# A change to a kernel

A Trainium2 kernel in raw Bass. Each change is traced through the code before it is run; then its result is given, and at the end why.

## The inputs

From the reference program:

~~~python
D_MODEL = 1024
BATCH = 1
SEQ = 256
DEPTH = 2
LRU_WIDTH = D_MODEL // 2
LRU_HEADS = 8
LRU_HEAD_DIM = LRU_WIDTH // LRU_HEADS
CONV_WIDTH = 4
LRU_C = 8.0
RWKV_WIDTH = D_MODEL // 2
RWKV_HEAD_DIM = 64
RWKV_HEADS = RWKV_WIDTH // RWKV_HEAD_DIM
DECAY_LORA = 64
AAA_LORA = 64
GATE_LORA = 128
RWKV_IN = 3 * RWKV_WIDTH + DECAY_LORA + AAA_LORA + GATE_LORA
EVEN_IN = 2 * LRU_WIDTH + RWKV_IN
GN_EPS = 64e-5
DIFF_HEAD_DIM = 64
DIFF_HEADS = D_MODEL // (2 * DIFF_HEAD_DIM)
DIFF_V_DIM = 2 * DIFF_HEAD_DIM
QKV_DIM = 2 * DIFF_HEADS * 2 * DIFF_HEAD_DIM + DIFF_HEADS * DIFF_V_DIM
ROPE_DIM = DIFF_HEAD_DIM // 4
ROPE_THETA = 500000.0
Q_BLOCK = 128
FFN_DIM = 2816
N_EXPERTS = 8
TOP_K = 2
EXPERT_DIM = 3584
RMS_EPS = 1e-6
F32 = jnp.float32
HEAD_DIM = 64
H_MLA = 8
H_MOBA = 8
MLA_WIDTH = H_MLA * HEAD_DIM
MOBA_WIDTH = H_MOBA * HEAD_DIM
D_MIX = MLA_WIDTH + MOBA_WIDTH
Q_LORA = 256
KV_LORA = 128
NOPE_DIM = 64
ROPE_DIM_2 = 32
V_DIM = HEAD_DIM
QK_DIM = NOPE_DIM + ROPE_DIM_2
def setup_inputs(seed=0):
    out = dict(first_inputs(seed))
    for name, value in second_inputs(seed + 1).items():
        if name != "x":
            out[name + "_2"] = value
    return out
def setup_inputs(seed=0):
    import zlib
    import numpy as np
    out = dict(_drawn_inputs(seed))
    spreads = {}
    factors = {'e_gate_a_b': 8.0,
     'e_gate_x_b': 8.0,
     'e_k_k': 5.003,
     'e_k_a': 2.867,
     'e_gn_w': 3.784,
     'e_gn_b': 3.861,
     'o_k_norm': 3.204,
     'o_lambda_q1': 2.719,
     'o_subln': 4.035,
     'norm_g_2': 8.0,
     'b_ada_2': 8.0,
     'mla_q_norm_g_2': 8.0,
     'mla_w_uq_2': 2.847,
     'mla_kv_norm_g_2': 8.0,
     'mla_q_g_2': 8.0,
     'mla_k_g_2': 8.0,
     'moba_q_g_2': 8.0,
     'moba_k_g_2': 8.0,
     'rel_bias_2': 4.944}
    for name, (base, spread) in spreads.items():
        noise = np.random.default_rng([zlib.crc32(name.encode()), seed]).standard_normal(out[name].shape)
        drawn = base * np.exp(spread * noise) if base else spread * noise
        out[name] = __import__('jax').numpy.asarray(drawn.astype(out[name].dtype))
    for name, factor in factors.items():
        out[name] = (out[name] * factor).astype(out[name].dtype)
    return out
~~~

## The kernel

This version passes the check below. Parts that the changes do not touch are left out, as marked.

~~~python
import math
from contextlib import ExitStack
import numpy as np
import concourse.bass as bass
from concourse import mybir
F32 = mybir.dt.float32
F32R = mybir.dt.float32r
I32 = mybir.dt.int32
U32 = mybir.dt.uint32
ALU = mybir.AluOpType
ACT = mybir.ActivationFunctionType
AX = mybir.AxisListType.X
P = 128
T = 256
TT = T // P
D = 1024
KD = D // P
BANK = 512
W = 512
NC4 = W // P
HALF = 64
# ... lines 22 to 25 left out
NE = 8
EF = 3584
E_CHUNKS = [1024, 1024, 1024, 512]
# ... lines 29 to 56 left out
    same = (j // HALF) == (t // HALF)
# ... lines 58 to 70 left out
        join = (j // (2 * s) == t // (2 * s)) & (j % (2 * s) >= s) & (t % (2 * s) < s)
# ... lines 72 to 82 left out
    at, where = 0, {}
# ... lines 84 to 88 left out
BIAS_ROW = 384
# ... lines 90 to 106 left out
        self.bank = []
        self.index = {}
    def add(self, name, who, bank=None):
        self.index[name] = len(self.by)
        self.bank.append(len(self.by) % 8 if bank is None else bank)
        self.by.append(who)
    def emptied_before(self, i):
        earlier = [j for j in range(i) if self.bank[j] == self.bank[i]]
# ... lines 115 to 118 left out
    def filled(self, name):
        return self.index[name] + 1
FFN_CHUNKS = [(0, FFN % BANK)] + [(FFN % BANK + c * BANK, BANK) for c in range(FFN // BANK)]
LEVELS = (2, 4, 8, 16, 32)
# ... lines 123 to 127 left out
def make_plan():
    plan = Plan()
    add = plan.add
# ... lines 131 to 138 left out
    for c in W_IN_ORDER:
# ... lines 140 to 144 left out
        elif c == W_IN_ORDER[3]:
            add("key_sum", "a")
            for u in range(2):
                add(("gate_g", u), "a")
            for u in range(2):
                add(("key_norm", u), "v")
# ... lines 151 to 188 stand in the diff
        add(("w_out", 0, m), "v", 2 + m)
    add(("w_out", 1, 0), "v", 4)
    norm("ffn", 0)
    add(("w_out", 1, 1), "v", 5)
    norm("ffn", 1)
    last = len(FFN_CHUNKS) - 1
# ... lines 195 to 314 left out
PLAN = make_plan()
# ... lines 316 to 318 left out
        self.index = {}
# ... lines 320 to 323 left out
        self.before = []
# ... lines 325 to 329 left out
        pair = self.ring[self.turn % len(self.ring)]
# ... lines 331 to 335 left out
    def add(self, name, dims, src, fill, split=True):
        self.index[name] = len(self.rows)
        self.rows.append((name, dims, src, fill if not split else None))
        if split:
            self.place_next()
            self.split.append(name)
            if fill is None:
                self.firsts += 1
            self.used[name] = ("fill", fill) if fill is not None else ("half", self.firsts)
# ... lines 345 to 418 left out
ZQ = HEAD0 + 512
ZV = ZQ + 1024
# ... lines 421 to 424 left out
    def __call__(self, instruction, to=None):
        sem = self.own if to is None else to
# ... lines 427 to 429 left out
    def twice(self, instruction, sem):
        self.made[sem.num] = self.made.get(sem.num, 0) + 2
        instruction.then_inc(sem, 2)
        self.eng.wait_ge(sem, self.made[sem.num])
# ... lines 434 to 436 left out
def build(nc, I, consts, buckets, out):
# ... lines 438 to 440 left out
    with ctx:
        def sb(name, shape, dt=F32):
            return ctx.enter_context(nc.sbuf_tensor(name, shape, dt))
        def sem(name):
            return ctx.enter_context(nc.semaphore(name))
        X = sb("X", [P, TT, D])
        xn_base = -(-nc.sbuf_base // 32) * 32
        XN = sb("XN", [P, TT, D])
        xt_base = -(-nc.sbuf_base // 32) * 32
        XT = sb("XT", [P, KD, T])
        YT = sb("YT", [P, KD, T])
# ... lines 452 to 462 left out
        bank = ctx.enter_context(nc.psum_tensor("bank", [P, 8 * BANK], F32))
        banks = [bank[:, i * BANK:(i + 1) * BANK] for i in range(8)]
        def R(at, n):
            assert at + n <= 25930
            return BIG[:, 12288 + at:12288 + at + n]
        def cst(name):
            at, n = WHERE[name]
            return CST[:, at:at + n]
        def prm(name, i=0):
            at = PARAM_AT[name] + i
            return PRM[:, at:at + 1]
# ... lines 474 to 479 left out
        filled = sem("bank_filled")
# ... lines 481 to 486 left out
        x_high = sem("x_high_ready")
# ... lines 488 to 511 left out
        lru_done = sem("lru_done")
# ... lines 513 to 523 left out
        decay_arg = sem("lru_decay_arg_ready")
        decay_ready = sem("lru_decay_ready")
        root_arg = sem("lru_root_arg_ready")
        root_ready = sem("lru_root_ready")
        shifted = sem("shifted_ready")
# ... lines 529 to 531 left out
        exps_ready = sem("decay_exps_ready")
        key_squares = sem("key_squares_ready")
        key_roots = sem("key_inverse_norms_ready")
# ... lines 535 to 540 stand in the diff
        gn_var = sem("group_variance_ready")
        gn_root = sem("group_root_ready")
        yT_ready = sem("mixer_result_ready")
# ... lines 544 to 583 left out
        def fill(pe, name):
            i = PLAN.index[name]
            before = PLAN.emptied_before(i)
            if before is not None:
                pe.wait_ge(emptied[before[0]], before[1])
            return banks[PLAN.bank[i]]
        def take(eng, name):
            eng.wait_ge(filled, PLAN.filled(name))
            return banks[PLAN.bank[PLAN.index[name]]]
        def wait_taken(eng, name):
            i = PLAN.index[name]
            who = PLAN.by[i]
            eng.wait_ge(emptied[who], sum(w == who for w in PLAN.by[:i + 1]))
# ... lines 597 to 601 left out
        def wait_used(eng, name):
            how, what = halves.used[name]
            if how == "fill":
                eng.wait_ge(filled, PLAN.filled(what))
# ... lines 606 to 612 left out
        def at_head(tt, h):
            return tt * 8 + h % 2 * 4 + h // 2
        def v3(ap, n):
            return ap.rearrange("p (a b) -> p a b", a=n)
        PS = v3(R(0, CT_RW * T), CT_RW)
        GG = v3(R(3584, 1024), 4)
        BON = v3(R(4608, 1024), 4)
        KB = v3(R(5632, 1024), 4)
        KT = v3(R(6656, 1024), 4)
        QR = R(7680, 2048).rearrange("p (c w t) -> p c w t", c=4, w=2)
        TMK = v3(R(9728, 1024), TT)
        TMT = v3(R(10752, 1024), TT)
        TMV = v3(R(11776, 1024), TT)
# ... lines 626 to 634 left out
        TWX = R(23600, 256)
# ... lines 636 to 638 left out
        LX = v3(YT[:, :, :].rearrange("p a b -> p (a b)")[:, 0:4 * (T + CONV - 1)], 4)
        XC, LG = BIAS[:, 0:4, :], BIAS[:, 4:8, :]
        GA, GX = XT[:, 0:4, :], XT[:, 4:8, :]
        T1, T2 = v3(R(17920, 1024), 4), v3(XN[:, 1, :], 4)
        B1T = v3(R(12800, 1024), 16)
        CB2 = v3(R(14848, 2048), 16)
# ... lines 645 to 651 stand in the diff
        ZVAL, OVAL = v3(R(0, 1024), TT), v3(R(1024, 1024), TT)
        SAN = R(3072, 512)
        OO = v3(R(6656, 1024), TT)
        GSQ = v3(R(9728, 1024), TT)
        DS = v3(R(6144, 256), 4)
        ROWB = R(23040, BIAS_ROW)
        BUCK = R(25500, BIAS_ROW)
        ROWS = R(3968, 2 * P)
        SIL = v3(R(18432, 1024), 2)
        HH = v3(R(19456, 1024), 2)
        E_SIL = v3(R(18432, 1024), 2)
# ... lines 663 to 666 left out
        def split_part(name, at, n, base=big_base):
# ... lines 668 to 681 left out
        XTH = v3(split_part("x_high", 0, 2048, xn_base), KD)
# ... lines 683 to 727 left out
        s_pl = small(16).rearrange("p (c k) -> p c k", c=4)
        s_mean = small(16)
        s_var = small(16)
# ... lines 731 to 742 left out
        s_relb = small(8)
# ... lines 744 to 818 left out
        def e_tile_used(eng, it, q):
# ... lines 820 to 824 left out
            else:
                eng.wait_ge(m_first, it * N_INNER + E_INNER.index((kind, c, j)) + 1)
        def e_load(sp, expert, q):
# ... lines 828 to 836 left out
            sp.dma_start(dst, src).then_inc(m_loaded[q % E_SLOTS], 16)
# ... lines 838 to 844 left out
        def expert_loads(sp):
            sp.wait_ge(low_ready, halves.split.index(("w_o", 1, 1)) + 1)
            for q in range(RAW):
                e_load(sp, 0, q)
            sp.wait_ge(filled, PLAN.filled(("w_o", 1, 1)))
# ... lines 850 to 864 left out
        def bc(a, axis, shape):
            return a.unsqueeze(axis).broadcast_to(shape)
        @block.sync
        def _(sp):
            sp.dma_start(X[:, :, :], I["x"][0].rearrange("(m p) d -> p m d", p=P)).then_inc(x_loaded, 16)
            sp.dma_start(CST[:, 0:P], consts[:, 0:P]).then_inc(ident_loaded, 16)
            for i, (name, dims, src, fill_after) in enumerate(halves.rows):
# ... lines 872 to 876 left out
                elif i >= RAW:
                    before = halves.rows[i - RAW]
                    if before[3] is not None:
                        sp.wait_ge(filled, PLAN.filled(before[3]))
                    else:
                        sp.wait_ge(low_ready, halves.split.index(before[0]) + 1)
                at = i % RAW * HALF_TILE
                dst = BIG[:, at:at + dims[0] * dims[1]].rearrange("p (k n) -> p k n", k=dims[0])
                sp.dma_start(dst, src).then_inc(raw_loaded[i % RAW], 16)
# ... lines 886 to 891 left out
        def _(pool):
# ... lines 893 to 914 left out
            for dst, src in loads:
                pool.dma_start(dst, src, allow_slow_non_contiguous=True).then_inc(small_loaded, 16)
# ... lines 917 to 921 left out
            for dst, name in ((GAW, "e_gate_a_w"), (GXW, "e_gate_x_w")):
                src = I[name][0].rearrange("(c h) i j -> h i c j", h=2)
# ... lines 924 to 929 stand in the diff
            pool.wait_ge(bias_saved, 16)
            pool.wait_ge(lru_done, 1)
            pool.dma_start(BIAS[:, :, :], bass.AP(scratch.tensor, 127, [[BIAS_ROW - 1, P], [P * BIAS_ROW, NE], [1, T]]))\
                .then_inc(bias_loaded, 16)
            inverse_root(1)
            def modulation_weights(first, end):
                for q in range(first, end):
# ... lines 937 to 939 left out
                    for h in range(2):
                        l, n0 = divmod(i * ADA_W + h * 1024, 3 * D)
                        src = I["w_ada_2"][l][k * P:(k + 1) * P, n0:n0 + 1024]
                        pool.dma_start(ADAW[q % ADA_SLOTS][:, h * 1024:(h + 1) * 1024], src)\
                            .then_inc(ada_loaded[q % ADA_SLOTS], 16)
            pool.wait_ge(filled, PLAN.filled(("Up", 0, 1)))
# ... lines 946 to 958 left out
        def _(pe):
            mm = nc.tensor.matmul
# ... lines 961 to 990 left out
            def by_token(name, tile, n, ready=None, between=None):
# ... lines 992 to 1046 left out
            def lru_gates():
                pe.wait_ge(lru_w_loaded, 16 * 4)
                pe.wait_ge(conv_ready, 1)
                for u in range(4):
                    w = (GAW, GXW)[u // 2]
                    b = fill(pe, ("lru_gate", u))
                    for j in range(2):
                        c = 2 * (u % 2) + j
                        last = mm(b[:, j * T:(j + 1) * T], w[:, c, :], XC[:, c, :], start=True, stop=True)
                    last.then_inc(filled, 1)
# ... lines 1057 to 1102 left out
            def rows_by_token(units):
                for u in units:
                    src = (KB, KT, PS[:, 8:12, :])[u // 2]
                    b = fill(pe, ("by_token", u))
                    for c in range(4):
                        last = nc.tensor.transpose(b[:, c * P:(c + 1) * P],
                                                   src[:, c, (u % 2) * P:(u % 2 + 1) * P], IDENT)
                    last.then_inc(filled, 1)
# ... lines 1111 to 1128 left out
            def head_blocks(name, tt, lhs, rhs, n):
                b = [fill(pe, (name, tt, q)) for q in range(2)]
                for c in range(4):
                    for q in range(2):
                        for k in range(2):
                            r, t = slice(HALF * q, HALF * q + HALF), slice(tt * P + HALF * k, tt * P + HALF * k + HALF)
                            last = mm(b[q][HALF * k:HALF * k + HALF, c * n:(c + 1) * n], lhs(r, c, t), rhs(r, c, t),
# ... lines 1136 to 1165 stand in the diff
                            for r in chunks:
# ... lines 1167 to 1174 stand in the diff
                    for h in range(8):
                        for r in chunks:
# ... lines 1177 to 1223 stand in the diff
                    w_out_banks[c] = [fill(pe, ("w_out", c, m)) for m in range(TT)]
                high, low = split_half(pe, ("w_out", c, j))
                for m in range(TT):
                    if m and between is not None:
                        between()
                    t = slice(m * P, (m + 1) * P)
                    for k in range(4):
                        x = 4 * j + k
                        signal = (filled if j else first_half_used if m else None) if k == 3 else None
                        three_passes(w_out_banks[c][m], XTH[:, x, t], high[:, k, :], XTL[:, x, t], low[:, k, :],
# ... lines 1234 to 1636 left out
        def _(v):
# ... lines 1638 to 1641 left out
            MUL, ADD, SUB = ALU.mult, ALU.add, ALU.subtract
# ... lines 1643 to 1651 left out
            def low(n=1):
                for g in range(lows[0], min(lows[0] + n, len(halves.split))):
                    whole = raw(v, halves.split[g])
                    n_ = whole.shape[1]
                    v.wait_ge(high_ready, g + 1)
                    high_at, low_at = halves.pairs[g]
                    V(tt_(WM[low_at][:, 0:n_], whole, WM[high_at][:, 0:n_].bitcast(F32), SUB), low_ready)
                    lows[0] = g + 1
# ... lines 1660 to 1753 left out
            def token_shift(c):
# ... lines 1755 to 1763 left out
                v.sem_inc(shifted, 1)
# ... lines 1765 to 1820 left out
            def lru_decay():
                wait_taken(v, ("lru_gate", 3))
                for c in range(4):
                    V(ts(T1[:, c, :], GA[:, c, :], s_l[5][:, c:c + 1], None, MUL), decay_arg if c == 3 else None)
            def lru_root_argument():
                v.wait_ge(decay_ready, 1)
                V(stt(T2, T1, 1.0, T2, ADD, MUL), root_arg)
            def lru_input():
                v.wait_ge(root_ready, 1)
                V(tt_(T2, T2, GX, MUL))
            def lru_scan(cs):
# ... lines 1832 to 1882 stand in the diff
                V(tt_(XTL[:, c:c + 4, :], YT[:, c:c + 4, :], XTH[:, c:c + 4, :].bitcast(F32), SUB), y_low)
            def parities(a):
                return a.rearrange("p (c q t) -> p q c t", q=2, t=HALF)
            def group_mean(m):
                wait_taken(v, ("O", 2 * m + 1, 1))
                V(tt_(OO[:, m, :], OO[:, m, :], OVAL[:, m, :], ADD))
                V(d.reduce_sum(s_mean[:, 8 * m:8 * m + 8], v3(OO[:, m, :], 8), AX))
                V(ts(s_mean[:, 8 * m:8 * m + 8], s_mean[:, 8 * m:8 * m + 8], 1.0 / 64, None, MUL))
            def group_centred(m):
                heads = v3(OO[:, m, :], 8)
                V(tt_(heads, heads, bc(s_mean[:, 8 * m:8 * m + 8], 2, [P, 8, 64]), SUB))
                V(tt_(GSQ[:, m, :], OO[:, m, :], OO[:, m, :], MUL))
            def group_variance(m):
                var = s_var[:, 8 * m:8 * m + 8]
                V(d.reduce_sum(var, v3(GSQ[:, m, :], 8), AX))
                V(ts(var, var, 1.0 / 64, 64e-5, MUL, ADD), gn_var)
            def group_scaled(m):
                var, heads = s_var[:, 8 * m:8 * m + 8], v3(OO[:, m, :], 8)
                v.wait_ge(gn_root, m + 1)
                V(d.reciprocal(var, var))
                V(tt_(heads, heads, bc(var, 2, [P, 8, 64]), MUL), gn_ready)
            def group_out(m):
                t = slice(m * P, (m + 1) * P)
                b = take(v, ("OT", m))
                v.wait_ge(bonus_shifted, 4)
                for c in range(4):
# ... lines 1909 to 1949 stand in the diff
            add_row(("w_out",), 0, 0)
            add_row(("w_out",), 0, 1)
            low()
            add_row(("w_out",), 1, 0)
            x_out(("ffn", "xT"), lambda i: prm("e_ln_ffn", i), units=(0, 1))
            add_row(("w_out",), 1, 1)
            low()
            x_out(("ffn", "xT"), lambda i: prm("e_ln_ffn", i), units=(2, 3))
# ... lines 1958 to 1976 left out
            def hidden_low(c):
                kt = FFN_CHUNKS[c][1] // P
                for m in range(TT):
                    b = take(v, ("hT", c, m))[:, 0:kt * P].rearrange("p (k s) -> p k s", s=P)
                    x_lows[0] += 1
                    v.wait_ge(x_high, x_lows[0])
# ... lines 1983 to 2392 left out
                def values_out(u):
                    at = 512 * (u < 4) + 2 * (u % 4) * 64
                    b = take(v, ("pair", l, "values", u))[:, 0:260].rearrange("p (m c w) -> p m c w", m=TT, c=2)
                    rcb = s_rcb4[:, u % 2]
                    V(d.reciprocal(rcb, b[:, :, :, 0]))
                    V(tt_(O2[:, :, at:at + P].rearrange("p m (c w) -> p m c w", c=2), b[:, :, :, 1:65],
                          bc(rcb, 3, [P, TT, 2, 64]), MUL), ev)
# ... lines 2400 to 2458 left out
        def _(act):
# ... lines 2460 to 2491 left out
            def root(n, ready, to, a):
                act.wait_ge(ready, n)
                A(f(a, a, ACT.Sqrt), to)
# ... lines 2495 to 2510 left out
            def sigmoids(name, to, biases):
                for u in range(4):
                    b = take(act, (name, u))
                    for j in range(2):
                        c = 2 * (u % 2) + j
                        A(f(to[u // 2][:, c, :], b[:, j * T:(j + 1) * T], ACT.Sigmoid, bias=prm(biases[u // 2], c)),
                          ea if j else None)
            def token_rows(u):
                A(f((TMK, TMT, TMV)[u // 2][:, u % 2, :], take(act, ("by_token", u)), ACT.Copy), ea)
# ... lines 2520 to 2528 left out
            act.wait_ge(shifted, 1)
# ... lines 2530 to 2542 left out
            act.wait_ge(shifted, 2)
# ... lines 2544 to 2547 left out
            A(f(s_kn, take(act, "key_sum")[:, 0:16], ACT.Sqrt), ea)
            for u in range(2):
                b = take(act, ("gate_g", u)).rearrange("p (c t) -> p c t", c=2)
                A(f(GG[:, 2 * u:2 * u + 2, :], b, ACT.Copy), ea)
            high()
            high()
            unshifted(4)
            high()
            for u in (2, 3):
# ... lines 2557 to 2602 stand in the diff
            high()
            act.wait_ge(y_low, 2)
            high()
            x_out(("ffn", "xT"), lambda i: prm("e_ln_ffn", i), units=(0, 1))
# ... lines 2607 to 2664 left out
            def exponentials(u):
                act.wait_ge(maxima, u + 1)
                if u >= 2:
                    act.wait_ge(filled, PLAN.filled(("diff", "weightsT", u - 2, 1)))
                for c in range(2):
                    for m in range(TT):
                        at0, w = (2 * (u % 2) + c) * BANK + m * P, (m + 1) * P
                        q = 32 * (u // 4) + 8 * m + 2 * (u % 4) + c
                        A(f(EE[:, u % 2, c, m * P:m * P + w], bank[:, at0:at0 + w], ACT.Exp,
                            bias=s_nm3[:, u % 2, c, m:m + 1], scale=s_qk[:, q:q + 1]),
                          exps if (c, m) == (1, 1) else None)
                act.sem_inc(emptied["e"], 2)
            def weights_out(u):
                for c in range(2):
                    b = take(act, ("diff", "weightsT", u, c))[:, 0:3 * P].rearrange("p (k q) -> p k q", k=3)
                    if u >= 2 and c == 0:
                        act.wait_ge(filled, PLAN.filled(("diff", "values", u - 2, 1)))
                    A(f(PT[:, u % 2, c], b, ACT.Copy), ea)
            def head_out_squares(u):
                wait_taken(act, ("diff", "values", u, 1))
# ... lines 2685 to 2904 left out
    twice = [np.asarray(inputs[n])[l] for l in range(DEPTH2) for n in ("moba_q_g_2", "moba_k_g_2")]
# ... lines 2906 to 2935 left out
~~~

## The check

Each version is built for the chip and then run in the instruction-level simulator with its race detector on. The run must end, and the outputs must be finite and agree with the reference within bounds. A version can fail by a data race, a semaphore race, a deadlock, NaN or inf, wrong values, a read of memory that it has not written, or a refusal by the build. The simulator fills memory that was never written with NaN and refuses most reads of bytes that still belong to an earlier tile.

## Change 1, to the kernel above

~~~diff
--- before.py
+++ after.py
@@ -151,38 +151,79 @@
         elif c == W_IN_ORDER[4]:
             for u in range(2):
                 add(("bonus", u), "v")
-    for tt in range(TT):
-        for at, name in enumerate(("AB", "CB")):
-            for q in range(2):
-                add((name, tt, q), "v", 4 * tt + 2 * at + q)
-    for tt in range(TT):
+    def inverse_use(n, tt):
+        a = 4 * tt + (2 if n % 2 != tt else 0)
+        for g in range(2):
+            add(("U", n, 2 * tt + g), "a", a + g)
+    def inverse_steps(n, tt):
+        a, b = (4 * tt + (2 if (n % 2 != tt) == flip else 0) for flip in (True, False))
+        for g, at in enumerate((b, a)):
+            add(("dY", n, 2 * tt + g), "v", at)
+            if n < len(LEVELS) - 1:
+                add(("dX", n, 2 * tt + g), "v", at + 1)
+    def pair(name, tt, at):
         for q in range(2):
-            add(("A", tt, q), "v", 2 * tt + q)
+            add((name, tt, q), "v", at + q)
+    def by_token(u, at):
+        add(("by_token", u), "a", at)
+    def values(tt, z, o):
+        add(("ZV", tt), "a", z)
+        add(("OV", tt), "a", o)
+    pair("AB", 0, 0)
+    pair("A", 0, 2)
     for u in range(4):
-        add(("lru_gate", u), "a")
-    for u in (4, 5, 0, 1, 2, 3):
-        add(("by_token", u), "a")
-    for s in LEVELS:
-        for g in range(4):
-            add(("U", s, g), "a")
-        for g in range(4):
-            add(("dY", s, g), "v")
-            if s < LEVELS[-1]:
-                add(("dX", s, g), "v")
-    add("bias", "a", 5)
-    add(("ZV", 0), "a", 6)
-    add(("OV", 0), "a", 7)
-    for c in range(4):
-        for q in range(2 if c else 0):
+        add(("lru_gate", u), "a", u)
+    inverse_use(0, 0)
+    inverse_steps(0, 0)
+    pair("AB", 1, 4)
+    inverse_use(1, 0)
+    inverse_steps(1, 0)
+    pair("A", 1, 6)
+    inverse_use(2, 0)
+    by_token(4, 6)
+    by_token(0, 7)
+    inverse_steps(2, 0)
+    pair("CB", 0, 4)
+    inverse_use(3, 0)
+    inverse_use(0, 1)
+    by_token(2, 4)
+    inverse_steps(3, 0)
+    inverse_steps(0, 1)
+    inverse_use(4, 0)
+    inverse_use(1, 1)
+    inverse_steps(4, 0)
+    values(0, 0, 1)
+    pair("CB", 1, 2)
+    inverse_steps(1, 1)
+    inverse_use(2, 1)
+    add(("SA", 0), "v", 2)
+    inverse_steps(2, 1)
+    add(("dS", 0), "v", 3)
+    for q in range(2):
+        add(("O", 0, q), "a", q)
+    inverse_use(3, 1)
+    by_token(5, 2)
+    for q in range(2):
+        add(("Z", 1, q), "v", q)
+    inverse_steps(3, 1)
+    add(("SA", 1), "v", 2)
+    inverse_use(4, 1)
+    add(("dS", 1), "v", 3)
+    for q in range(2):
+        add(("O", 1, q), "a", q)
+    by_token(1, 2)
+    inverse_steps(4, 1)
+    by_token(3, 3)
+    add("bias", "a", 2)
+    values(1, 7, 5)
+    for c in (2, 3):
+        for q in range(2):
             add(("Z", c, q), "v", q)
         add(("SA", c), "v", 2)
-        if c == 0:
-            add(("ZV", 1), "a", 0)
-            add(("OV", 1), "a", 1)
         if c < 3:
             add(("dS", c), "v", 3)
         for q in range(2):
-            add(("O", c, q), "a", 4 + 2 * (c % 2) + q)
+            add(("O", c, q), "a", 2 * c + q)
     for m in range(TT):
         add(("OT", m), "v", m)
     for m in range(TT):
@@ -535,6 +576,8 @@
         shift_scaled = sem("unshifted_part_ready")
         chunk_ops = sem("chunk_operands_ready")
         inverse_in = sem("inverse_operands_ready")
+        lower_ready = sem("lower_blocks_ready")
+        joins_ready = sem("level_operands_ready")
         state_ready = sem("state_ready")
         gn_ready = sem("group_norm_ready")
         bonus_shifted = sem("bonus_with_norm_shift_ready")
@@ -645,7 +688,7 @@
         AL = v3(R(18944, 1024), 16)
         YI = v3(R(20992, 1024), 16)
         XI = v3(YT[:, 0:4, :].rearrange("p a b -> p (a b)"), 16)
-        AM = v3(R(0, 1024), 16)
+        AM = [v3(R(at, 1024), 16) for at in (0, 13824)]
         UU = v3(XN[:, 0, :], 16)
         ST = [v3(R(2048, 256), 4), v3(R(5632, 256), 4)]
         ZS = R(2560, 512)
@@ -924,6 +967,16 @@
                 for h in range(2):
                     pool.dma_start(dst[64 * h:64 * h + 64, :, 64 * h:64 * h + 64], src[h])\
                         .then_inc(lru_w_loaded, 16)
+            def level_operands(tt):
+                q = slice(8 * tt, 8 * tt + 8)
+                pool.wait_ge(lower_ready, tt + 1)
+                for n, s in enumerate(LEVELS):
+                    if n > 1:
+                        pool.wait_ge(filled, PLAN.filled(("U", n - 2, 2 * tt + 1)))
+                    g.tensor_tensor(out=AM[n % 2][:, q, :], in0=AL[:, q, :], op=ALU.mult,
+                                    in1=bc(cst(f"join{s}"), 1, [P, 8, HALF])).then_inc(joins_ready, 1)
+            level_operands(0)
+            level_operands(1)
             wait_taken(pool, "bias")
             rows = scratch.rearrange("h (q i) -> h q i", q=P)
             pool.dma_start(rows, ROWB[0:NE, :].unsqueeze(1).broadcast_to([NE, P, BIAS_ROW])).then_inc(bias_saved, 16)
@@ -1136,30 +1189,35 @@
                                       start=True, stop=True)
                         if c == 3:
                             last.then_inc(filled, 1)
-            for tt in range(TT):
-                for name, src in (("AB", KB), ("CB", KT)):
+            def key_products(name, tt):
+                src = KT if name == "CB" else KB
+                if name == "A":
+                    head_blocks("A", tt, lambda r, c, t: QR[r, c, 0, t], lambda r, c, t: KB[r, c, t], HALF)
+                else:
                     head_blocks(name, tt, lambda r, c, t: src[r, c, t], lambda r, c, t: QR[r, c, :, t], P)
-            for tt in range(TT):
-                head_blocks("A", tt, lambda r, c, t: QR[r, c, 0, t], lambda r, c, t: KB[r, c, t], HALF)
-            lru_gates()
-            pe.wait_ge(shifted, 4)
-            rows_by_token((4, 5, 0, 1, 2, 3))
             chunks = [slice(0, HALF), slice(HALF, P)]
-            for n, s in enumerate(LEVELS):
-                for gr in range(4):
-                    pe.wait_ge(inverse_in, 4 * n + gr + 1)
-                    b = fill(pe, ("U", s, gr))
+            def inverse_use(n, tt):
+                pe.wait_ge(joins_ready, len(LEVELS) * tt + n + 1)
+                for gr in (2 * tt, 2 * tt + 1):
+                    if n:
+                        wait_taken(pe, ("dY", n - 1, gr))
+                    else:
+                        pe.wait_ge(inverse_in, tt + 1)
+                    b = fill(pe, ("U", n, gr))
                     for i in range(4):
                         for r in chunks:
-                            last = mm(b[r, i * HALF:(i + 1) * HALF], AM[r, 4 * gr + i, :], YI[r, 4 * gr + i, :],
-                                      start=True, stop=True)
+                            last = mm(b[r, i * HALF:(i + 1) * HALF], AM[n % 2][r, 4 * gr + i, :],
+                                      YI[r, 4 * gr + i, :], start=True, stop=True)
                     last.then_inc(filled, 1)
-                for gr in range(4):
-                    wait_taken(pe, ("U", s, gr))
+            def inverse_steps(n, tt):
+                for gr in (2 * tt, 2 * tt + 1):
+                    wait_taken(pe, ("U", n, gr))
+                    if n:
+                        wait_taken(pe, ("dX", n - 1, gr))
                     for name in ("dY", "dX"):
-                        if name == "dX" and s == LEVELS[-1]:
+                        if name == "dX" and n == len(LEVELS) - 1:
                             continue
-                        b = fill(pe, (name, s, gr))
+                        b = fill(pe, (name, n, gr))
                         for i in range(4):
                             k = 4 * gr + i
                             lhs, rhs = (XI, UU) if name == "dY" else (UU, XI)
@@ -1167,8 +1225,6 @@
                                 last = mm(b[r, i * HALF:(i + 1) * HALF], lhs[r, k, :], rhs[r, k, :],
                                           start=True, stop=True)
                         last.then_inc(filled, 1)
-            b = fill(pe, "bias")
-            mm(b[0:NE, 0:BIAS_ROW], s_relb[0:32, :], BUCK[0:32, :], start=True, stop=True).then_inc(filled, 1)
             def from_values(tt):
                 for name, w in (("ZV", 0), ("OV", 1)):
                     b = fill(pe, (name, tt))
@@ -1177,47 +1233,105 @@
                             last = mm(b[r, h * 64:(h + 1) * 64], CB2[r, at_head(tt, h), w * HALF:(w + 1) * HALF],
                                       TMV[r, tt, h * 64:(h + 1) * 64], start=True, stop=True)
                     last.then_inc(filled, 1)
-            from_values(0)
-            wait_taken(pe, ("dY", LEVELS[-1], 3))
-            for c in range(4):
+            heads = [(h // 2, h % 2, chunks[h % 2], slice(h * HALF, (h + 1) * HALF)) for h in range(8)]
+            out = {}
+            def from_state(c, b, w, start, stop):
+                r, t0 = chunks[c % 2], slice(c * HALF, (c + 1) * HALF)
+                for p, q, ch, at in heads:
+                    last = mm(b[q][r, p * HALF:(p + 1) * HALF], QR[ch, p, w, t0], ST[c % 2][ch, p, :],
+                              start=start and p == 0, stop=stop and p == 3, skip_group_check=True)
+                    if stop and p == 3:
+                        last.then_inc(filled, 1)
+            def state_values(c):
+                pe.wait_ge(state_ready, c)
+                from_state(c, [fill(pe, ("Z", c, q)) for q in range(2)], 0, True, True)
+            def state_outputs(c):
+                out[c] = [fill(pe, ("O", c, q)) for q in range(2)]
+                if c:
+                    from_state(c, out[c], 1, True, False)
+            def corrections(c):
                 tt, r = c // 2, chunks[c % 2]
-                t0 = slice(c * HALF, (c + 1) * HALF)
-                heads = [(h // 2, h % 2, chunks[h % 2], slice(h * HALF, (h + 1) * HALF)) for h in range(8)]
-                def from_state(b, w, start, stop):
-                    for p, q, ch, at in heads:
-                        last = mm(b[q][r, p * HALF:(p + 1) * HALF], QR[ch, p, w, t0], ST[c % 2][ch, p, :],
-                                  start=start and p == 0, stop=stop and p == 3, skip_group_check=True)
-                        if stop and p == 3:
-                            last.then_inc(filled, 1)
-                out = [fill(pe, ("O", c, q)) for q in range(2)]
-                if c:
-                    pe.wait_ge(state_ready, c)
-                    from_state([fill(pe, ("Z", c, q)) for q in range(2)], 0, True, True)
-                    from_state(out, 1, True, False)
-                    wait_taken(pe, ("Z", c, 1))
-                else:
-                    wait_taken(pe, ("ZV", 0))
+                wait_taken(pe, ("Z", c, 1) if c else ("ZV", 0))
                 z = ZS if c else ZVAL[:, 0, :]
                 b = fill(pe, ("SA", c))
                 for h, (p, q, ch, at) in enumerate(heads):
                     last = mm(b[r, at], YI[r, at_head(tt, h), :], z[r, at], start=h == 0, stop=h == 7,
                               skip_group_check=True)
                 last.then_inc(filled, 1)
-                if c == 0:
-                    from_values(1)
+            def state_change(c):
+                tt, r = c // 2, chunks[c % 2]
                 wait_taken(pe, ("SA", c))
-                if c < 3:
-                    b = fill(pe, ("dS", c))
-                    for p, q, ch, at in heads:
-                        to = b[ch, p * HALF:(p + 1) * HALF]
-                        mm(to, TMK[r, tt, at], SAN[r, at], start=True, stop=False, skip_group_check=True)
-                        last = mm(to, TMT[r, tt, at], TMV[r, tt, at], start=False, stop=True, skip_group_check=True)
-                    last.then_inc(filled, 1)
+                b = fill(pe, ("dS", c))
+                for p, q, ch, at in heads:
+                    to = b[ch, p * HALF:(p + 1) * HALF]
+                    mm(to, TMK[r, tt, at], SAN[r, at], start=True, stop=False, skip_group_check=True)
+                    last = mm(to, TMT[r, tt, at], TMV[r, tt, at], start=False, stop=True, skip_group_check=True)
+                last.then_inc(filled, 1)
+            def outputs(c):
+                tt, r = c // 2, chunks[c % 2]
                 for h, (p, q, ch, at) in enumerate(heads):
-                    last = mm(out[q][r, p * HALF:(p + 1) * HALF], B1T[r, at_head(tt, h), :], SAN[r, at],
+                    last = mm(out[c][q][r, p * HALF:(p + 1) * HALF], B1T[r, at_head(tt, h), :], SAN[r, at],
                               start=c == 0 and p == 0, stop=p == 3, skip_group_check=True)
                     if p == 3:
                         last.then_inc(filled, 1)
+            last_level = len(LEVELS) - 1
+            key_products("AB", 0)
+            key_products("A", 0)
+            lru_gates()
+            inverse_use(0, 0)
+            inverse_steps(0, 0)
+            key_products("AB", 1)
+            inverse_use(1, 0)
+            inverse_steps(1, 0)
+            key_products("A", 1)
+            inverse_use(2, 0)
+            pe.wait_ge(shifted, 4)
+            rows_by_token((4, 0))
+            inverse_steps(2, 0)
+            key_products("CB", 0)
+            inverse_use(3, 0)
+            inverse_use(0, 1)
+            rows_by_token((2,))
+            inverse_steps(3, 0)
+            inverse_steps(0, 1)
+            inverse_use(4, 0)
+            inverse_use(1, 1)
+            inverse_steps(4, 0)
+            from_values(0)
+            key_products("CB", 1)
+            inverse_steps(1, 1)
+            inverse_use(2, 1)
+            wait_taken(pe, ("dY", last_level, 1))
+            corrections(0)
+            inverse_steps(2, 1)
+            state_change(0)
+            state_outputs(0)
+            outputs(0)
+            inverse_use(3, 1)
+            rows_by_token((5,))
+            state_values(1)
+            inverse_steps(3, 1)
+            corrections(1)
+            inverse_use(4, 1)
+            state_change(1)
+            state_outputs(1)
+            outputs(1)
+            rows_by_token((1,))
+            inverse_steps(4, 1)
+            rows_by_token((3,))
+            b = fill(pe, "bias")
+            mm(b[0:NE, 0:BIAS_ROW], s_relb[0:32, :], BUCK[0:32, :], start=True, stop=True).then_inc(filled, 1)
+            from_values(1)
+            wait_taken(pe, ("dY", last_level, 3))
+            for c in (2, 3):
+                state_values(c)
+                state_outputs(c)
+                corrections(c)
+                if c < 3:
+                    state_change(c)
+                else:
+                    wait_taken(pe, ("SA", c))
+                outputs(c)
             w_out_banks = {}
             def w_out_half(c, j, between=None):
                 if j == 0:
@@ -1832,51 +1946,86 @@
                 for c in cs:
                     V(d.tensor_tensor_scan(T1[:, c, :], GA[:, c, :], T2[:, c, :], 0.0, MUL, ADD))
             def lru_gated():
-                v.wait_ge(filled, PLAN.filled(("dY", LEVELS[-1], 3)))
+                v.wait_ge(filled, PLAN.filled(("dY", len(LEVELS) - 1, 3)))
                 V(tt_(YT[:, 0:4, :], T1, LG, MUL), lru_done)
             pair = CST[:, WHERE["before_chunk"][0]:WHERE["before_chunk"][0] + P]
             def blocks_of(tt):
                 return slice(8 * tt, 8 * tt + 8)
-            for tt in range(TT):
-                take(v, ("AB", tt, 1))
-                x = bank[:, 4 * tt * BANK:(4 * tt + 2) * BANK].rearrange("p (i w t) -> p i w t", w=2, t=HALF)
+            def pair_at(name, tt):
+                take(v, (name, tt, 1))
+                at = PLAN.bank[PLAN.index[(name, tt, 0)]] * BANK
+                return bank[:, at:at + 2 * BANK]
+            def products_with_b(tt):
+                x = pair_at("AB", tt).rearrange("p (i w t) -> p i w t", w=2, t=HALF)
                 V(tt_(YI[:, blocks_of(tt), :], x[:, :, 0, :], bc(cst("join1_up"), 1, [P, 8, HALF]), MUL))
                 V.twice(tt_(B1T[:, blocks_of(tt), :], x[:, :, 1, :], bc(cst("until_chunk"), 1, [P, 8, HALF]), MUL), ev)
-                take(v, ("CB", tt, 1))
-                x = bank[:, (4 * tt + 2) * BANK:(4 * tt + 4) * BANK].rearrange("p (i x) -> p i x", x=P)
+            def products_with_k(tt):
+                x = pair_at("CB", tt).rearrange("p (i x) -> p i x", x=P)
                 V.twice(tt_(CB2[:, blocks_of(tt), :], x, bc(pair, 1, [P, 8, P]), MUL), ev)
-            def join(s, gr):
-                q = slice(4 * gr, 4 * gr + 4)
-                V(tt_(AM[:, q, :], AL[:, q, :], bc(cst(f"join{s}"), 1, [P, 4, HALF]), MUL), inverse_in)
-            for tt in range(TT):
+            def inverse_start(tt):
                 q = blocks_of(tt)
-                take(v, ("A", tt, 1))
-                x = bank[:, 2 * tt * BANK:(2 * tt + 2) * BANK].rearrange("p (q x) -> p q x", q=2)[:, :, 0:4 * HALF]
+                x = pair_at("A", tt).rearrange("p (q x) -> p q x", q=2)[:, :, 0:4 * HALF]
                 after = cst("after_chunk").unsqueeze(1).unsqueeze(1).broadcast_to([P, 2, 4, HALF])
                 V.twice(tt_(AL[:, q, :].rearrange("p (q c) t -> p q c t", q=2),
                             x.rearrange("p q (c t) -> p q c t", c=4), after, MUL), ev)
+                v.sem_inc(lower_ready, 1)
                 V(tt_(XI[:, q, :], AL[:, q, :], bc(cst("join1"), 1, [P, 8, HALF]), MUL))
                 V(tt_(XI[:, q, :], bc(cst("ident_chunk"), 1, [P, 8, HALF]), XI[:, q, :], SUB))
-                V(tt_(YI[:, q, :], bc(cst("ident_chunk"), 1, [P, 8, HALF]), YI[:, q, :], SUB))
-                join(LEVELS[0], 2 * tt)
-                join(LEVELS[0], 2 * tt + 1)
+                V(tt_(YI[:, q, :], bc(cst("ident_chunk"), 1, [P, 8, HALF]), YI[:, q, :], SUB), inverse_in)
+            def inverse_steps(n, tt):
+                for gr in (2 * tt, 2 * tt + 1):
+                    q = slice(4 * gr, 4 * gr + 4)
+                    b = v3(take(v, ("dY", n, gr))[:, 0:4 * HALF], 4)
+                    V(tt_(YI[:, q, :], YI[:, q, :], b, SUB), ev)
+                    if n < len(LEVELS) - 1:
+                        b = v3(take(v, ("dX", n, gr))[:, 0:4 * HALF], 4)
+                        V(tt_(XI[:, q, :], XI[:, q, :], b, SUB), ev)
+            def rows_of(c):
+                return slice(64 * (c % 2), 64 * (c % 2) + 64)
+            def parities(a):
+                return a.rearrange("p (c q t) -> p q c t", q=2, t=HALF)
+            def values_summed(c):
+                r = rows_of(c)
+                take(v, ("Z", c, 1))
+                wait_taken(v, ("ZV", c // 2))
+                by_parity = bank[r, 0:2 * BANK].rearrange("p (q x) -> p q x", q=2)[:, :, 0:4 * HALF]
+                V.twice(tt_(parities(ZS[r, :]), by_parity.rearrange("p q (c t) -> p q c t", c=4),
+                            parities(ZVAL[r, c // 2, :]), ADD), ev)
+            def corrections_out(c):
+                r = rows_of(c)
+                V(ts(SAN[r, :], take(v, ("SA", c))[r, :], -1.0, None, MUL), ev)
+            def next_state(c):
+                b = v3(take(v, ("dS", c))[:, 0:4 * HALF], 4)
+                if c:
+                    V(tt_(DS, b, ST[c % 2], ADD), ev)
+                else:
+                    V(d.tensor_copy(DS, b), ev)
+                V(tt_(ST[(c + 1) % 2], DS, bc(s_pl[:, :, c], 2, [P, 4, HALF]), MUL), state_ready)
+            products_with_b(0)
+            inverse_start(0)
+            inverse_steps(0, 0)
+            products_with_b(1)
+            inverse_steps(1, 0)
+            inverse_start(1)
+            inverse_steps(2, 0)
+            products_with_k(0)
+            inverse_steps(3, 0)
+            inverse_steps(0, 1)
+            inverse_steps(4, 0)
+            products_with_k(1)
+            inverse_steps(1, 1)
             lru_decay()
+            corrections_out(0)
+            inverse_steps(2, 1)
+            next_state(0)
             V(tt_(GX, GX, XC, MUL))
-            for n, s in enumerate(LEVELS):
-                for gr in range(4):
-                    q = slice(4 * gr, 4 * gr + 4)
-                    b = v3(take(v, ("dY", s, gr))[:, 0:4 * HALF], 4)
-                    V(tt_(YI[:, q, :], YI[:, q, :], b, SUB), ev)
-                    if s < LEVELS[-1]:
-                        b = v3(take(v, ("dX", s, gr))[:, 0:4 * HALF], 4)
-                        V(tt_(XI[:, q, :], XI[:, q, :], b, SUB), ev)
-                        join(LEVELS[n + 1], gr)
-                if n == 1:
-                    lru_root_argument()
-                elif n == 2:
-                    lru_input()
-                elif n == 3:
-                    lru_scan((0, 1))
+            values_summed(1)
+            inverse_steps(3, 1)
+            corrections_out(1)
+            lru_root_argument()
+            next_state(1)
+            inverse_steps(4, 1)
+            low()
             def y_lows(c):
                 x_lows[0] += 1
                 v.wait_ge(x_high, x_lows[0])
@@ -1909,41 +2058,27 @@
                     V(stt(YT[:, 4 + c, t], b[:, c * P:(c + 1) * P], prm("e_gn_w", c), BON[:, c, t], MUL, ADD),
                       ev if c == 3 else None)
                 V(tt_(YT[:, 4:8, t], YT[:, 4:8, t], GG[:, :, t], MUL), yT_ready if m else None)
-            lru_scan((2, 3))
+            values_summed(2)
+            lru_input()
+            corrections_out(2)
+            lru_scan((0,))
+            next_state(2)
+            lru_scan((1, 2))
+            values_summed(3)
+            lru_scan((3,))
+            corrections_out(3)
             lru_gated()
-            for c in range(4):
-                r = slice(64 * (c % 2), 64 * (c % 2) + 64)
-                if c:
-                    take(v, ("Z", c, 1))
-                    wait_taken(v, ("ZV", c // 2))
-                    by_parity = bank[r, 0:2 * BANK].rearrange("p (q x) -> p q x", q=2)[:, :, 0:4 * HALF]
-                    V.twice(tt_(parities(ZS[r, :]), by_parity.rearrange("p q (c t) -> p q c t", c=4),
-                                parities(ZVAL[r, c // 2, :]), ADD), ev)
-                if c == 2:
-                    group_mean(0)
-                V(ts(SAN[r, :], take(v, ("SA", c))[r, :], -1.0, None, MUL), ev)
-                if c == 2:
-                    group_centred(0)
-                elif c == 3:
-                    group_variance(0)
-                if c < 3:
-                    b = v3(take(v, ("dS", c))[:, 0:4 * HALF], 4)
-                    if c:
-                        V(tt_(DS, b, ST[c % 2], ADD), ev)
-                    else:
-                        V(d.tensor_copy(DS, b), ev)
-                    V(tt_(ST[(c + 1) % 2], DS, bc(s_pl[:, :, c], 2, [P, 4, HALF]), MUL), state_ready)
-                if c < 2:
-                    low()
+            low()
             y_lows(0)
+            for m in range(TT):
+                group_mean(m)
+                group_centred(m)
+                group_variance(m)
             group_scaled(0)
+            group_scaled(1)
+            group_out(0)
+            group_out(1)
             lambda_difference()
-            group_mean(1)
-            group_centred(1)
-            group_variance(1)
-            group_out(0)
-            group_scaled(1)
-            group_out(1)
             low()
             y_lows(4)
             low()
@@ -2557,46 +2692,61 @@
                 b = take(act, ("w_in", u)).rearrange("p (c t) -> p c t", c=2)
                 A(f(LG[:, 2 * u - 4:2 * u - 2, :], b, ACT.Gelu_apprx_tanh), ea)
             high()
+            sigmoids("lru_gate", (GA, GX), ("e_gate_a_b", "e_gate_x_b"))
+            def inverse_uses(n, tt):
+                for gr in (2 * tt, 2 * tt + 1):
+                    b = v3(take(act, ("U", n, gr))[:, 0:4 * HALF], 4)
+                    A(f(UU[:, 4 * gr:4 * gr + 4, :], b, ACT.Copy), ea)
+            def values_out(tt):
+                A(f(ZVAL[:, tt, :], take(act, ("ZV", tt)), ACT.Copy), ea)
+                A(f(OVAL[:, tt, :], take(act, ("OV", tt)), ACT.Copy), ea)
+            def outputs_out(c):
+                r = slice(64 * (c % 2), 64 * (c % 2) + 64)
+                take(act, ("O", c, 1))
+                at = PLAN.bank[PLAN.index[("O", c, 0)]] * BANK
+                by_parity = bank[r, at:at + 2 * BANK].rearrange("p (q x) -> p q x", q=2)[:, :, 0:4 * HALF]
+                A.twice(f(OO[r, c // 2, :].rearrange("p (c q t) -> p q c t", q=2, t=HALF),
+                          by_parity.rearrange("p q (c t) -> p q c t", c=4), ACT.Copy), ea)
+            inverse_uses(0, 0)
+            inverse_uses(1, 0)
+            inverse_uses(2, 0)
+            token_rows(4)
+            token_rows(0)
+            inverse_uses(3, 0)
+            inverse_uses(0, 1)
+            token_rows(2)
+            inverse_uses(4, 0)
+            inverse_uses(1, 1)
+            values_out(0)
+            inverse_uses(2, 1)
+            act.wait_ge(decay_arg, 1)
+            A(f(T2, T1, ACT.Tanh))
+            outputs_out(0)
+            inverse_uses(3, 1)
+            token_rows(5)
+            A(f(GA, T1, ACT.Exp, scale=-1.0))
+            A(f(T1, T1, ACT.Exp, scale=-2.0), decay_ready)
+            inverse_uses(4, 1)
+            outputs_out(1)
+            token_rows(1)
+            token_rows(3)
+            A(f(ROWB[0:NE, :], take(act, "bias")[0:NE, 0:BIAS_ROW], ACT.Copy), ea)
+            values_out(1)
+            root(1, root_arg, root_ready, T2)
+            outputs_out(2)
+            wait_taken(act, ("bonus", 1))
+            for c in range(4):
+                A(f(BON[:, c, :], BON[:, c, :], ACT.Identity, bias=prm("e_gn_b", c)), bonus_shifted)
+            outputs_out(3)
+            act.wait_ge(lru_done, 1)
+            A(f(XTH[:, 0:4, :], YT[:, 0:4, :], ACT.Copy), x_high)
+            root(1, gn_var, gn_root, s_var[:, 0:8])
+            root(2, gn_var, gn_root, s_var[:, 8:16])
             A(f(s_cc, PRM[:, PARAM_AT["c_2"]:PARAM_AT["c_2"] + KD], ACT.Silu), c_silu)
             act.wait_ge(lam_dots, 1)
             A(f(s_lam[:, 0:2], s_lam[:, 0:2], ACT.Exp), lam_exps)
             act.wait_ge(angles, 1)
             A(f(s_ang, s_ang, ACT.Sin), sines)
-            sigmoids("lru_gate", (GA, GX), ("e_gate_a_b", "e_gate_x_b"))
-            for u in (4, 5, 0, 1, 2, 3):
-                token_rows(u)
-            for n, s in enumerate(LEVELS):
-                for gr in range(4):
-                    b = v3(take(act, ("U", s, gr))[:, 0:4 * HALF], 4)
-                    A(f(UU[:, 4 * gr:4 * gr + 4, :], b, ACT.Copy), ea)
-                if n == 0:
-                    act.wait_ge(decay_arg, 1)
-                    A(f(T2, T1, ACT.Tanh))
-                    A(f(GA, T1, ACT.Exp, scale=-1.0))
-                    A(f(T1, T1, ACT.Exp, scale=-2.0), decay_ready)
-                elif n == 2:
-                    root(1, root_arg, root_ready, T2)
-                elif n == 3:
-                    wait_taken(act, ("bonus", 1))
-                    for c in range(4):
-                        A(f(BON[:, c, :], BON[:, c, :], ACT.Identity, bias=prm("e_gn_b", c)), bonus_shifted)
-            A(f(ROWB[0:NE, :], take(act, "bias")[0:NE, 0:BIAS_ROW], ACT.Copy), ea)
-            for tt in range(TT):
-                A(f(ZVAL[:, tt, :], take(act, ("ZV", tt)), ACT.Copy), ea)
-                A(f(OVAL[:, tt, :], take(act, ("OV", tt)), ACT.Copy), ea)
-            for c in range(4):
-                r = slice(64 * (c % 2), 64 * (c % 2) + 64)
-                if c == 3:
-                    root(1, gn_var, gn_root, s_var[:, 0:8])
-                take(act, ("O", c, 1))
-                at = (4 + 2 * (c % 2)) * BANK
-                by_parity = bank[r, at:at + 2 * BANK].rearrange("p (q x) -> p q x", q=2)[:, :, 0:4 * HALF]
-                A.twice(f(OO[r, c // 2, :].rearrange("p (c q t) -> p q c t", q=2, t=HALF),
-                          by_parity.rearrange("p q (c t) -> p q c t", c=4), ACT.Copy), ea)
-                if c == 1:
-                    act.wait_ge(lru_done, 1)
-                    A(f(XTH[:, 0:4, :], YT[:, 0:4, :], ACT.Copy), x_high)
-            root(2, gn_var, gn_root, s_var[:, 8:16])
             high()
             act.wait_ge(yT_ready, 1)
             A(f(XTH[:, 4:8, :], YT[:, 4:8, :], ACT.Copy), x_high)
~~~

### Trace

1. Hunks in order.
   - Plan: fixed banks and a new order for AB, A, CB, lru_gate, U, dY, dX, by_token, ZV, OV, SA, dS, Z, O, bias.
   - Semaphores: adds `lower_ready` and `joins_ready`.
   - AM becomes two tiles, at R(0) and R(13824).
   - Pool: new `level_operands(0)` and `(1)`, which make AM.
   - PE: the stages become functions, with tt=0 and tt=1 interleaved. `rows_by_token` is split into (4,0), (2,), (5,), (1,), (3,).
   - Vector: the same interleaving. LRU steps and group norm are moved, and `inverse_in` is signalled once per tt.
   - ACT: the matching order; the roots and the silu, exp and sin work are moved.

2. Does the fill order match the plan, since `take` waits on one count, `filled`? From CB(1) on, PE issues steps(1,1), U(2,1), SA0, steps(2,1), dS0, O0, U(3,1), by5, Z1, steps(3,1), SA1, U(4,1), dS1, O1, by1, steps(4,1), by3, bias, ZV1, OV1. The plan lists the same. For c=2 the O banks are obtained before SA, but the O matmuls that increment come after dS, as planned. The counts agree.

3. Do the emptied counts follow the plan? Vector order is AB0, A0, steps(0,0), AB1, steps(1,0), A1, steps(2,0), CB0, steps(3,0), steps(0,1), steps(4,0), CB1, steps(1,1), SA0, steps(2,1), dS0, Z1, steps(3,1), SA1, dS1, steps(4,1), then Z2, SA2, dS2, Z3, SA3. ACT order is U(0..2,0), by4, by0, U(3,0), U(0,1), by2, U(4,0), U(1,1), ZV0/OV0, U(2,1), O0, U(3,1), by5, U(4,1), O1, by1, by3, bias, ZV1/OV1, O2, O3. Both are plan order.

4. Can the pool stall the chain? `level_operands(0)` waits for `lower_ready` 1, then for U(0,1), U(1,1) and U(2,1), indices being (n, group). These are PE's own earlier fills. `level_operands(1)` needs `lower_ready` 2 from `inverse_start(1)`, which follows vector steps(1,0). PE reaches U(0,1st of tt=1) only after `inverse_use(3,0)`. No cycle appears here.
   ACT's `decay_arg` wait is met by `lru_decay()` before `corrections_out(0)`. Vector's `decay_ready` wait is met by the Exp after by5, which PE issues before `corrections(1)`. No cycle there either.

5. AM space: B1T is 12800..13824, AM[1] is 13824..14848, CB2 starts at 14848. They are disjoint. AM[0] at R(0..1024) shares bytes with ZVAL. ZVAL[:,0] covers 0..512, the tt=0 half of AM[0]; ACT writes it after ZV(0) is filled, and PE issues ZV(0) after `inverse_use(4,0)`. The Trainium skill's TensorE page says matmuls complete in program order, so those AM reads are finished. ZVAL[:,1] follows `inverse_use(4,1)` likewise. AM rewrites for n=2,3,4 wait for U(n-2), so they too are ordered.

6. The transposes formerly all ran before any state work; now by5, by1 and by3 run late. Their sources are KB = R(5632,1024), KT = R(6656,1024) and PS[:,8:12] = R(2048..3072). Other tiles share these bytes:
   - ST[0] = R(2048..2304) and ZS = R(2560..3072), in PS.
   - ST[1] = R(5632..5888), which is KB[:,0,:].
   - DS = R(6144..6400), which is KB[:,2,:].
   - OO = R(6656..7680), exactly KT.

7. Is by_token(5) safe? It reads PS[:,8:12,128:256]. ZS is first written by `values_summed(1)` after Z(1) is filled, and PE issues Z(1) after by5. ST[0] is first written by `next_state(1)`, after dS(1), later still. Ordered, so by5 is safe.

8. Is by_token(1) safe? It reads KB[:,c,128:256], including R(6272..6400) for c=2 and R(5760..5888) for c=0. `next_state(0)` has already run: it writes DS and then ST[1], and signals `state_ready`. PE waited for that in `state_values(1)` (`pe.wait_ge(state_ready, c)`) before by1. So by1 certainly transposes state values in heads of c=0 and DS values in c=2. TMK[:,1] is wrong, and `state_change(2)` consumes it.

9. Is the second DS write ordered with by1? Vector `next_state(1)` runs `V(tt_(DS, b, ST[c % 2], ADD), ev)` after taking dS(1). PE, after dS(1), issues O(1) and then by1.
   - The fill of by1 uses bank 2, whose previous tenant is SA(1), emptied by `corrections_out(1)`, which comes before `next_state(1)`.
   - O(1) uses banks 0 and 1, whose previous tenants are Z(1,q), emptied earlier.
   - `state_ready` is only awaited to 1 by then; the wait for 2 comes at `state_values(2)`.
   
   In the other direction, vector's wait on dS(1) covers only matmuls issued up to dS(1); by1 comes after it. So the vector write of R(6144..6400) and the PE read of R(6272..6400) have no order: a data race.

10. Is by_token(3) safe against OO? `outputs_out(0)` writes partitions 0..63 of R(6656..7168), which is KT[:,0:2,:], and PE later waits on ACT's emptying of U(3,1), so that write is ordered and the data is corrupt. `outputs_out(1)` writes partitions 64..127 of the same columns after O(1). PE's by3 fills bank 3, whose previous tenant is dS(1), emptied by vector. `inverse_steps(4,1)` waits for U(4,1) from ACT, which precedes `outputs_out(1)`. Banks 4..7 used there bring no later ACT wait. A second unordered pair.

11. Could a left-out line separate these? The helper definitions of `fill`, `take`, `rows_by_token` and the tiles are printed, and the stage order between dS(1) and by3 is entirely in the diff. The hidden part of `emptied_before` can only name a bank's earlier tenants, which steps 9 and 10 take up.

12. Remaining places, briefly. The group norm now runs for both m after `corrections_out(3)`; `group_mean` waits for O taken. GSQ = R(9728) shares TMK, whose last read precedes O(2). These close.

13. Weighing: the overlaps of steps 8 to 10 exist on every schedule. The stale source alone would give finite wrong results. The unordered DS write against the by1 read, and OO against by3, come during the run, before outputs are compared, and the race detector is on. The forecast is therefore a data race first, with wrong values behind it.

Verdict before the run: it fails with a data race (chance of passing: 3 in 100).

### Result

The version failed with a data race.

~~~text
PsumBankConflict: PSUM bank conflict (core 0): PE WRITE(bank) and the earlier PE WRITE(bank) both use PSUM bank 0, partitions 64-95, and nothing orders them: the earlier instruction is PE instruction #1233 and engine PE is only synchronized with PE instructions through #1194. PSUM collision: two Tensor Engine matmuls from different row tiles (stationary operands at SBUF partitions 0 and 64, tiling mode 64x64) write the same PSUM bank quadrant (partitions 64-127 and 64-127) without ordering. The PE array runs different row tiles of one tiling mode concurrently; on trn2 this is NRT error 1004 (PSUM_COLLISION) at 4 or more fp32 columns per matmul and silently wrong sums at 1-2 columns.
Prior Instruction I-2298 :  PE Matmult out=[dt.float32@bank_set+262336:[[4096, 64], [1, 64]]] in=[dt.float32@BIG_set+18112:[[38218, 64], [1, 64]], dt.float32@BIG_set+21824:[[38218, 64], [1, 64]]] start_tensor_calc=False stop_tensor_calc=False tile_size=(64, 64) tile_position=(0, 64) 
Current Instruction I-2300 :  PE Matmult out=[dt.float32@bank_set+262144:[[4096, 64], [1, 64]]] in=[dt.float32@BIG_set+2461312:[[38218, 64], [1, 64]], dt.float32@BIG_set+2471040:[[38218, 64], [1, 64]]] start_tensor_calc=False stop_tensor_calc=False tile_size=(64, 64) tile_position=(64, 64) 
~~~

## Trying a fix

Instruction I-2298 writes bank 0, partition 64, column 192, from `ST[1]` at partition 0: the last q=0 matmul of `state_outputs(1)`. I-2300 writes partition 64, column 0, from `SAN` and `B1T` at partition 64: `outputs(1)`. Formerly the `SA` matmuls and `wait_taken(pe, ("SA", c))` stood between them. The change put `state_outputs(1)` after `state_change(1)`, so that wait covers only earlier matmuls; queue order does not separate row tiles. The repair must start `O` before `SA(1)`, as the loop for c=2, 3 does. `O(0)` has no state matmuls. Trace steps 8 to 10 found a further fault: late by_token(1) and (3) read `KB` and `KT` after `ST[1]`, `DS` and `OO` reuse them. Both must precede `dS(0)` and `O(0)`; banks 0 and 1 stand free after `values(0, 0, 1)`.

~~~diff
--- before.py
+++ after.py
@@ -197,4 +197,6 @@
     inverse_steps(1, 1)
     inverse_use(2, 1)
+    by_token(1, 0)
+    by_token(3, 1)
     add(("SA", 0), "v", 2)
     inverse_steps(2, 1)
@@ -212,7 +214,5 @@
     for q in range(2):
         add(("O", 1, q), "a", q)
-    by_token(1, 2)
     inverse_steps(4, 1)
-    by_token(3, 3)
     add("bias", "a", 2)
     values(1, 7, 5)
@@ -1302,4 +1302,5 @@
             inverse_steps(1, 1)
             inverse_use(2, 1)
+            rows_by_token((1, 3))
             wait_taken(pe, ("dY", last_level, 1))
             corrections(0)
@@ -1312,12 +1313,10 @@
             state_values(1)
             inverse_steps(3, 1)
+            state_outputs(1)
             corrections(1)
             inverse_use(4, 1)
             state_change(1)
-            state_outputs(1)
             outputs(1)
-            rows_by_token((1,))
             inverse_steps(4, 1)
-            rows_by_token((3,))
             b = fill(pe, "bias")
             mm(b[0:NE, 0:BIAS_ROW], s_relb[0:32, :], BUCK[0:32, :], start=True, stop=True).then_inc(filled, 1)
@@ -2720,4 +2719,6 @@
             values_out(0)
             inverse_uses(2, 1)
+            token_rows(1)
+            token_rows(3)
             act.wait_ge(decay_arg, 1)
             A(f(T2, T1, ACT.Tanh))
@@ -2729,6 +2730,4 @@
             inverse_uses(4, 1)
             outputs_out(1)
-            token_rows(1)
-            token_rows(3)
             A(f(ROWB[0:NE, :], take(act, "bias")[0:NE, 0:BIAS_ROW], ACT.Copy), ea)
             values_out(1)
~~~

The wait on `SA(1)` now covers the state matmuls of `O(1)`. Its fill still waits for `Z(1)`, and its `filled` increments remain in `outputs(1)`, so counts hold. Both moved transposes precede `dS(0)` and `O(0)`, whose takers alone overwrite `KB` and `KT`; plan, PE and ACT move them alike. Banks 0 and 1 wait for ACT's earlier `values_out(0)`, so no cycle arises. Left-out consumers of the moved silu and sine work remain the main risk. Chance of passing: 77 in 100.

The patched version passed the check.

The run confirms that both mends pass together; neither was run alone, and no chip ran them. The patch cures: `SA(1)` now separates the two row tiles, and both transposes read their sources before reuse. It gives up their late places in the interleaving. "Both must precede `dS(0)` and `O(0)`" is too strong: by_token(1) needs the first, by_token(3) the second, and other addresses for `ST[1]`, `DS` and `OO` would also serve. "The repair must start `O` before `SA(1)`" is too strong as well: any wait before `outputs(1)` for the state matmuls to complete would serve. "whose takers alone overwrite `KB` and `KT`" is false: the takers of later `dS` and `O` write `DS` and `OO` too, but only after the moved reads. That no other tile reuses these bytes earlier rests partly on left-out lines.

## Why change 1 failed

The rule comes from the message and the Trainium skill's PSUM page: two matmuls of different row tiles of one tiling mode may not write one bank quadrant at once, and TensorE's queue order does not keep them apart. At the 64 fp32 columns per matmul used here, such a collision on trn2 raises error 1004.

The trace in hindsight. The trace reached the outcome by a cause other than the one reported. No step compared the row tiles of `state_outputs(1)` and `outputs(1)`, adjacent on PE; step 9 used O(1) only for issue order and emptied banks. Step 13's "The unordered DS write against the by1 read, and OO against by3" as what comes first is false: the reported pair is PE against PE in PSUM, and PE issues by1 after it.

Steps 8 to 10 hold against the code. Whether the detector flags those overlaps was not run, since the first error hid them and the one try mended both. The patched version keeps the shared addresses and moves the reads ahead of the writes. Step 11 leans partly on unseen `emptied_before` lines.

To carry over. When a change reorders PE matmuls that write one PSUM bank, or moves a wait between them, compare the SBUF start partitions of the writers. If two are different row tiles of one tiling mode on one bank quadrant, find a wait between them that rests on the completion of the first or of a later matmul, or an explicit drain.
